# A change to a kernel

A Trainium2 kernel in Tile for eight cores. Each change is traced through the code before it is run; then its result is given, and at the end why.

## The inputs

From the reference program:

~~~python
D_MODEL = 1024
BATCH = 1
SEQ = 1024
DEPTH = 1
ATTN_WIDTH = D_MODEL // 2
ATTN_HEAD_DIM = 64
ATTN_QK_DIM = ATTN_HEAD_DIM // 2
ATTN_HEADS = ATTN_WIDTH // ATTN_HEAD_DIM
POOL_WIDTH = D_MODEL // 4
POOL_WINDOWS = (2, 4, 8, 16)
POOL_GROUPS = len(POOL_WINDOWS)
POOL_GROUP_DIM = POOL_WIDTH // POOL_GROUPS
CONV_WIDTH = D_MODEL // 4
CONV_GROUPS = 4
CONV_K = 3
MIX_WIDTH = ATTN_WIDTH + POOL_WIDTH + CONV_WIDTH
IN_WIDTH = 3 * ATTN_WIDTH + POOL_WIDTH + 3 * CONV_WIDTH
D_FF = ((8 * D_MODEL // 3 + 255) // 256) * 256
Q_BLOCK = 128
EPS = 1e-6
kernel_name = "hymba_style_diffattn_pool_shortconv_encoder"
_drawn_inputs = setup_float32
def setup_float32(seed: int = 0) -> dict:
    key = jax.random.key(0)
    ks = jax.random.split(key, 20)
    f32 = jnp.float32
    n = lambda k, shape, s: jax.random.normal(k, shape, f32) * s
    return {
        "x": n(ks[0], (BATCH, SEQ, D_MODEL), 1.0),
        "c": n(ks[1], (BATCH, D_MODEL), 1.0),
        "w_ada": n(ks[2], (DEPTH, D_MODEL, 6 * D_MODEL), D_MODEL ** -0.5),
        "b_ada": n(ks[3], (DEPTH, 6 * D_MODEL), 0.02),
        "g_mix": 1.0 + n(ks[4], (DEPTH, D_MODEL), 0.1),
        "w_in": n(ks[5], (DEPTH, D_MODEL, IN_WIDTH), D_MODEL ** -0.5),
        "lambda_q1": n(ks[6], (DEPTH, ATTN_QK_DIM), 0.1),
        "lambda_k1": n(ks[7], (DEPTH, ATTN_QK_DIM), 0.1),
        "lambda_q2": n(ks[8], (DEPTH, ATTN_QK_DIM), 0.1),
        "lambda_k2": n(ks[9], (DEPTH, ATTN_QK_DIM), 0.1),
        "g_subln": 1.0 + n(ks[10], (DEPTH, ATTN_WIDTH), 0.1),
        "w_pool": n(ks[11], (DEPTH, POOL_GROUPS, POOL_GROUP_DIM, POOL_GROUP_DIM), POOL_GROUP_DIM ** -0.5),
        "pool_scale": 1.0 + n(ks[12], (DEPTH, POOL_WIDTH), 0.1),
        "conv_w": n(ks[13], (DEPTH, CONV_K, CONV_WIDTH), 0.5),
        "w_out": n(ks[14], (DEPTH, MIX_WIDTH, D_MODEL), MIX_WIDTH ** -0.5),
        "g_ffn": 1.0 + n(ks[15], (DEPTH, D_MODEL), 0.1),
        "w_gate_up": n(ks[16], (DEPTH, D_MODEL, 2 * D_FF), D_MODEL ** -0.5),
        "w_down": n(ks[17], (DEPTH, D_FF, D_MODEL), D_FF ** -0.5),
        "g_final": 1.0 + n(ks[18], (D_MODEL,), 0.1),
    }
def setup_float32(seed=0):
    import zlib
    import numpy as np
    out = dict(_drawn_inputs(seed))
    spreads = {}
    factors = {'lambda_q1': 8.0, 'lambda_k1': 8.0, 'lambda_q2': 6.15, 'lambda_k2': 8.0}
    for name, (base, spread) in spreads.items():
        noise = np.random.default_rng([zlib.crc32(name.encode()), seed]).standard_normal(out[name].shape)
        drawn = base * np.exp(spread * noise) if base else spread * noise
        out[name] = __import__('jax').numpy.asarray(drawn.astype(out[name].dtype))
    for name, factor in factors.items():
        out[name] = (out[name] * factor).astype(out[name].dtype)
    return out
def setup_inputs():
    return {k: jnp.asarray(v).astype(jnp.bfloat16) for k, v in setup_float32(0).items()}
~~~

## The kernel

This version passes the check below. Parts that the changes do not touch are left out, as marked.

~~~python
import contextlib
import numpy as np
import ml_dtypes
from concourse import bass, mybir
from concourse.libnrt import PhysicalAddress, logical_to_physical_core_id
from concourse.replica_groups import get_dma_mask_from_physical
BF = mybir.dt.bfloat16
F32 = mybir.dt.float32
AF = mybir.ActivationFunctionType
ALU = mybir.AluOpType
AX = mybir.AxisListType
ds = bass.ds
EPS = 1e-6
LAMBDA_INIT = 0.2
QSCALE = 32 ** -0.5
GROUPS = [list(range(8))]
A8 = ("core_a", "core_b", "hbm")
def input_shard_spec():
    return {
        "x": (None, A8, None),
        "c": (None, A8),
        "w_ada": (None, A8, None),
        "g_subln": (None, A8),
    }
# ... lines 25 to 29 left out
    aug = np.zeros((8, 5, 4, 1024))
# ... lines 31 to 50 left out
        aug=aug.astype(bf), ct=ct.astype(bf),
        ident=np.eye(128).astype(bf), edge=edge.astype(np.float32),
    )
def kernel(tc, ins, outs):
    with contextlib.ExitStack() as es:
        _body(tc, ins, outs, es)
def _body(tc, ins, outs, es):
    nc = tc.nc
    T = {k: nc.inline_tensor(v, name="tab_" + k) for k, v in _tables().items()}
# ... lines 60 to 62 left out
    PE, ACT, DVE, POOL, SP = nc.tensor, nc.scalar, nc.vector, nc.gpsimd, nc.sync
    SYNC = mybir.DependencyInfo(mybir.DependencyClass.Sync, mybir.DependencyReason.DATA)
# ... lines 65 to 71 left out
    attn = contextlib.ExitStack()
    at_ = attn.enter_context(tc.sbuf_pool(name="at_", bufs=1, side="right"))
    es.enter_context(tc.manual_schedule())
    ACT.preload_act_table_set("natural_log_exp_and_others")
    wz = per.tile([128, 512], BF, name="wz")
    DVE.memset(wz[:], 0.0)
    xo = per.tile([128, 1024], BF, name="xo")
    SP.dma_start(out=xo[:], in_=x)
    crow = per.tile([1, 128], BF, name="crow")
    SP.dma_start(out=crow[:], in_=ins["c"][:, :])
    ident = per.tile([128, 128], BF, name="ident")
    SP.dma_start(out=ident[:], in_=T["ident"][:, :])
    wa = ea.tile([128, 48, 128], BF, name="wa")
    adav = w_ada.rearrange("p (m c) -> p m c", c=128)
    SP.dma_start(out=wa[:, 0:16, :], in_=adav[:, 0:16, :])
    pid = SP.partition_id()
    pid_g = POOL.partition_id()
    G = ea.tile([128, 2, 10, 512], BF, name="G")
    Gv = G[:].rearrange("p a r (j c) -> p a r j c", c=128)
    for a in range(2):
        POOL.memset(Gv[:, a, 0, :, 120:128], 0.0)
        POOL.memset(Gv[:, a, 9, :, 0:8], 0.0)
    sm = per.tile([72, 128], BF, name="sm")
    for (o, n, src) in ((0, 48, ins["b_ada"][0]), (48, 8, ins["g_mix"][0]), (56, 8, ins["g_ffn"][0]),
                        (64, 6, ins["conv_w"][0].rearrange("k c -> (k c)")), (70, 2, ins["pool_scale"][0])):
        POOL.dma_start(out=sm[o:o + n, :], in_=src.rearrange("(a p) -> a p", p=128))
    wbd = mid.tile([128, 2, 128], BF, name="wbd")
    POOL.memset(wbd[:], 0.0)
    QK = at_.tile([128, 4, 1024], BF, name="QK")
    DVE.memset(QK[:].rearrange("p a b -> p (a b)").bitcast(F32), 0.0)
    wr = ea.tile([128, 8, 192], BF, name="wr")
    for s in range(3):
        SP.dma_start(out=wr[:, :, s * 64:(s + 1) * 64],
                     in_=w_in[:, ds(pid * 64 + s * 512, 64)].rearrange("(j p) c -> p j c", p=128))
    for p in range(2):
        SP.dma_start(out=QK[64 + 32 * p:69 + 32 * p, p:p + 3], in_=T["aug"][ds(pid, 1), :, p:p + 3, :].rearrange("o a b c -> (o a) b c"))
    CT = at_.tile([128, 128], BF, name="CT")
    SP.dma_start(out=CT[:], in_=T["ct"][ds(pid, 1)].rearrange("o a c -> (o a) c"))
    lv = per.tile([128, 4, 32], BF, name="lv")
    for i, nm in enumerate(("lambda_q1", "lambda_k1", "lambda_q2", "lambda_k2")):
        SP.dma_start(out=lv[:, i, :], in_=ins[nm][0].partition_broadcast(128))
    gb = per.tile([128, 64], BF, name="gb")
    SP.dma_start(out=gb[:], in_=ins["g_subln"][0].partition_broadcast(128))
    edge = mid.tile([128, 258], F32, name="edge")
    SP.dma_start(out=edge[:], in_=T["edge"][ds(pid, 1)].rearrange("o a b -> (o a) b"))
    for g in range(4):
        b = 64 * (g % 2)
        SP.dma_start(out=wbd[b:b + 64, g // 2, b:b + 64], in_=ins["w_pool"][0, g])
    bulk, issued = [], []
    wpc = wpo.tile([128, 8, 1024], BF, name="wpc", offset=0)
    wo = wpo.tile([128, 8, 1024], BF, name="wo", offset=16384)
    NT = [(i * 512, 512) for i in range(5)] + [(2560, 256)]
    NF = len(NT)
    gsrc = w_gu.rearrange("(j p) c -> p j c", p=128)
    wg, wd = {}, {}
    for h in range(2):
        bulk.append(lambda h=h: SP.dma_start(out=wa[:, 16 + 16 * h:32 + 16 * h, :], in_=adav[:, 16 + 16 * h:32 + 16 * h, :]))
    for h in range(2):
        bulk.append(lambda h=h: SP.dma_start(out=wpc[:, 4 * h:4 * h + 4, :], in_=w_in[512 * h:512 * h + 512, 1536:2560].rearrange("(j p) c -> p j c", p=128)))
    for h in range(2):
        bulk.append(lambda h=h: SP.dma_start(out=wo[:, 4 * h:4 * h + 4, :], in_=w_out[512 * h:512 * h + 512, :].rearrange("(j p) c -> p j c", p=128)))
    def q_gu(pool, i):
        def go(b, h):
            o, n = NT[i]
            if i not in wg:
                wg[i] = pool().tile([128, 2, 8, n], BF, name=f"wg{i}")
            return SP.dma_start(out=wg[i][:, b, 4 * h:4 * h + 4], in_=gsrc[:, 4 * h:4 * h + 4, 2816 * b + o:2816 * b + o + n])
        for b in range(2):
            for h in range(2):
                bulk.append(lambda b=b, h=h: go(b, h))
    def q_dn(i):
        def go(h):
            o, n = NT[i]
            nj = n // 128
            if i not in wd:
                wd[i] = (pools["late1"].tile([128, nj, 1024], BF, name=f"wd{i}") if i < 4 else
                         wpo.tile([128, nj, 1024], BF, name=f"wd{i}", offset=20480 + 8192 * (i - 4)))
            s = slice(h * nj // 2, (h + 1) * nj // 2)
            return SP.dma_start(out=wd[i][:, s], in_=w_dn[o + s.start * 128:o + s.stop * 128, :].rearrange("(j p) c -> p j c", p=128))
        for h in range(2):
            bulk.append(lambda h=h: go(h))
# ... lines 153 to 158 left out
    gfb = per.tile([128, 1024], BF, name="gfb")
    bulk.append(lambda: SP.dma_start(out=gfb[:], in_=ins["g_final"][:].partition_broadcast(128)))
    def pump(n, after=None):
        for _ in range(min(n, len(bulk))):
            d = bulk.pop(0)()
            if len(issued) >= 3:
                tc.add_manual_dep(d.ins, issued[-3].ins.name, SYNC, reason="pace")
            if after is not None:
                tc.add_manual_dep(d.ins, after.ins.name, SYNC, reason="gate")
                after = None
            issued.append(d)
    eps = per.tile([128, 1], F32, name="eps")
    DVE.memset(eps[:], EPS)
    one11 = per.tile([1, 1], BF, name="one11")
    DVE.memset(one11[:], 1.0)
    vaug = at_.tile([128, 8, 2, 65], BF, name="vaug")
    DVE.memset(vaug[:, :, :, 64:65], 1.0)
    def rsqrt(dst, ss, n, tag, bias=eps):
        ln = wk.tile([128, dst.shape[1]], F32, name="ln", tag="ln" + tag)
        ACT.activation(out=ln[:], in_=ss, func=AF.Ln, bias=bias[:], scale=1.0 / n)
        return ACT.activation(out=dst, in_=ln[:], func=AF.Exp, scale=-0.5)
    xoT = per.tile([128, 8, 128], BF, name="xoT")
    madA = ea.tile([128, 8, 16], F32, name="madA")
    madB = per.tile([128, 8, 32], F32, name="madB")
    mpA = per.tile([128, 16], F32, name="mpA")
    mpB = per.tile([128, 32], F32, name="mpB")
    smT = per.tile([128, 72], F32, name="smT")
    modsA = per.tile([128, 16], F32, name="modsA")
    modsB = per.tile([128, 32], F32, name="modsB")
    A1 = per.tile([128, 8], F32, name="A1")
    A2 = per.tile([128, 8], F32, name="A2")
    sh1b = per.tile([128, 8], BF, name="sh1b")
    ps = es.enter_context(tc.psum_pool(name="ps", bufs=1))
    BK = 2048
    pst = ps.tile([128, 512], F32, name="pst", offset=0)
    tp = [ps.tile([128, 4, 128], BF, name=f"tp{a}", offset=(1 + a) * BK) for a in range(2)]
    smp = ps.tile([128, 72], BF, name="smp", offset=3 * BK)
    pq = [ps.tile([128, 512], F32, name=f"pq{h}", offset=(4 + h) * BK) for h in range(2)]
    pvb = ps.tile([128, 64], F32, name="pvb", offset=3 * BK)
    pv = ps.tile([128, 8, 64], F32, name="pv", offset=7 * BK)
    def warm(pt, n):
        for _ in range(n):
            PE.matmul(pt[:], lhsT=wz[:, 0:128], rhs=wz[:], start=True, stop=True)
    dmy = ps.tile([128, 512], F32, name="dmy", offset=6 * BK)
    warm(dmy, 5)
    PE.matmul(pst[:, 0:1], lhsT=crow[:], rhs=one11[:], start=True, stop=True)
    warm(dmy, 2)
    ce = per.tile([128, 1], F32, name="ce")
    cact = per.tile([128, 1], BF, name="cact")
    ss = per.tile([128, 2], F32, name="ss")
    sst = per.tile([128, 1], F32, name="sst")
    rs = per.tile([128, 1], F32, name="rs")
    junk = wk.tile([128, 1024], BF, name="junk", bufs=1)
    xs = wk.tile([128, 1024], BF, name="xs", bufs=1)
    ACT.activation(out=junk[:, 0:512], in_=xo[:, 0:512], func=AF.Square, accum_out=ss[:, 0:1])
    DVE.scalar_tensor_tensor(out=junk[:, 512:1024], in0=xo[:, 512:1024], scalar=1.0, in1=xo[:, 512:1024],
                             op0=ALU.mult, op1=ALU.mult, accum_out=ss[:, 1:2])
    DVE.tensor_tensor(out=sst[:], in0=ss[:, 0:1], in1=ss[:, 1:2], op=ALU.add)
    rsqrt(rs[:], sst[:], 1024, "x")
    ACT.activation(out=ce[:], in_=pst[:, 0:1], func=AF.Exp, scale=-1.0)
    for h in range(2):
        DVE.tensor_scalar(out=xs[:, h * 512:(h + 1) * 512], in0=xo[:, h * 512:(h + 1) * 512], scalar1=rs[:], scalar2=None, op0=ALU.mult)
    DVE.tensor_scalar(out=ce[:], in0=ce[:], scalar1=1.0, scalar2=None, op0=ALU.add)
    DVE.reciprocal(out=ce[:], in_=ce[:])
    DVE.tensor_tensor(out=cact[:], in0=pst[:, 0:1], in1=ce[:], op=ALU.mult)
    for j in range(8):
        PE.transpose(out=tp[j // 4][:, j % 4, :], in_=xs[:, j * 128:(j + 1) * 128], identity=ident[:])
    for m in range(16):
        PE.matmul(pst[:, 16 + m:17 + m], lhsT=wa[:, m, :], rhs=cact[:], start=True, stop=True)
    warm(dmy, 2)
    PE.transpose(out=smp[:], in_=sm[:], identity=ident[0:72, 0:72])
    warm(dmy, 3)
    DVE.tensor_copy(out=xoT[:, 0:4, :], in_=tp[0][:])
    ACT.copy(out=xoT[:, 4:8, :], in_=tp[1][:])
    DVE.tensor_copy(out=mpA[:], in_=pst[:, 16:32])
    ACT.copy(out=smT[:], in_=smp[:])
# ... lines 235 to 245 left out
    DVE.tensor_reduce(out=modsA[:], in_=madA[:].rearrange("p r m -> p m r"), axis=AX.X, op=ALU.add)
    DVE.tensor_tensor(out=modsA[:], in0=modsA[:], in1=smT[:, 0:16], op=ALU.add)
    DVE.scalar_tensor_tensor(out=A1[:], in0=modsA[:, 8:16], scalar=1.0, in1=smT[:, 48:56], op0=ALU.add, op1=ALU.mult)
    gate = DVE.tensor_copy(out=sh1b[:], in_=modsA[:, 0:8])
    pump(7, after=gate)
    ws = ea.tile([128, 8, 192], BF, name="ws")
# ... lines 252 to 261 left out
    qkb = per.tile([128, 1], F32, name="qkb")
    qkbs = per.tile([128, 1], F32, name="qkbs")
    vb = per.tile([128, 64], F32, name="vb")
    DVE.tensor_copy(out=qkb[:], in_=pst[:, 64:65])
    DVE.tensor_scalar(out=qkbs[:], in0=qkb[:], scalar1=QSCALE, scalar2=None, op0=ALU.mult)
    DVE.tensor_copy(out=vb[:], in_=pvb[:])
    hown = mid.tile([128, 8, 144], BF, name="hown")
    for j in range(8):
        DVE.tensor_scalar(out=hown[:, j, 8:136], in0=xoT[:, j, :], scalar1=A1[:, j:j + 1], scalar2=modsA[:, j:j + 1],
                          op0=ALU.mult, op1=ALU.add)
    lp = per.tile([128, 2, 32], F32, name="lp")
    ls = per.tile([128, 2], F32, name="ls")
    neglam = per.tile([128, 1], F32, name="neglam")
    gbs = per.tile([128, 64], F32, name="gbs")
    lv2 = lv[:].rearrange("p (a b) f -> p a b f", b=2)
    DVE.tensor_tensor(out=lp[:], in0=lv2[:, :, 0, :], in1=lv2[:, :, 1, :], op=ALU.mult)
    DVE.tensor_reduce(out=ls[:], in_=lp[:], axis=AX.X, op=ALU.add)
    def qk(j0, j1, h):
        for j in range(j0, j1):
            last = PE.matmul(pq[h][:], lhsT=ws[:, j, 0:128], rhs=Gv[:, j // 4, 1 + 4 * h:5 + 4 * h, j % 4, :],
                             start=(j == 0), stop=(j == 7), skip_group_check=True)
        return last
    qk(0, 4, 1)
    qk(0, 4, 0)
# ... lines 286 to 289 left out
    halo = mid.tile([128, 8, 2, 8], BF, name="halo")
    for a in range(2):
        js = slice(4 * a, 4 * a + 4)
        POOL.tensor_copy(out=halo[:, js, 0, :], in_=Gv[:, a, ds(pid_g, 1), :, 120:128].rearrange("p o j c -> p (o j) c"))
        POOL.tensor_copy(out=halo[:, js, 1, :], in_=Gv[:, a, ds(pid_g + 2, 1), :, 0:8].rearrange("p o j c -> p (o j) c"))
    hv = halo[:].rearrange("p j s c -> p j (s c)")
    POOL.tensor_tensor(out=hv, in0=hv, in1=A1[:].unsqueeze(2).to_broadcast([128, 8, 16]), op=ALU.mult)
    POOL.tensor_tensor(out=hv, in0=hv, in1=modsA[:, 0:8].unsqueeze(2).to_broadcast([128, 8, 16]), op=ALU.add)
    for e in range(2):
        POOL.tensor_scalar(out=hown[:, :, 136 * e:136 * e + 8], in0=halo[:, :, e, :], scalar1=edge[:, e:e + 1],
                           scalar2=None, op0=ALU.mult)
    for h in (1, 0):
        sl = slice(h * 512, (h + 1) * 512)
        if h == 1:
            ACT.activation(out=QK[0:64, 1, sl], in_=pq[h][64:128, :], func=AF.Identity, bias=qkb[64:128, :])
        else:
            DVE.tensor_scalar(out=QK[0:64, 1, sl], in0=pq[h][64:128, :], scalar1=qkb[64:128, :], scalar2=None, op0=ALU.add)
        for p in range(2):
            R = slice(32 * p, 32 * p + 32)
            ACT.activation(out=QK[R, 3 * p, sl], in_=pq[h][R, :], func=AF.Identity, bias=qkbs[R, :], scale=QSCALE)
            if h == 1 and p == 0:
                ACT.activation(out=ls[:], in_=ls[:], func=AF.Exp)
        POOL.tensor_copy(out=QK[0:64, 2, sl], in_=QK[0:64, 1, sl])
    DVE.scalar_tensor_tensor(out=neglam[:], in0=ls[:, 1:2], scalar=-LAMBDA_INIT, in1=ls[:, 0:1],
                             op0=ALU.add, op1=ALU.subtract)
    DVE.scalar_tensor_tensor(out=vb[:], in0=vb[:], scalar=neglam[:], in1=vb[:], op0=ALU.mult, op1=ALU.add)
    DVE.tensor_scalar(out=gbs[:], in0=gb[:], scalar1=1.0 - LAMBDA_INIT, scalar2=None, op0=ALU.mult)
    def vproj(i0, i1):
        for i in range(i0, i1):
            for j in range(8):
                PE.matmul(pv[:, i, :], lhsT=Gv[:, j // 4, 1 + i, j % 4, :], rhs=ws[:, j, 128:192],
                          start=(j == 0), stop=(j == 7))
    asend = per.tile([128, 8, 64], BF, name="asend")
    arecv = per.tile([128, 8, 64], BF, name="arecv")
    mixT = per.tile([128, 8, 128], BF, name="mixT")
    gt1b = per.tile([128, 1024], BF, name="gt1b")
    gt2b = per.tile([128, 1024], BF, name="gt2b")
    AT = at_.tile([128, 8, 64], F32, name="AT")
    asq = per.tile([128, 8], F32, name="asq")
    ars = per.tile([128, 8], F32, name="ars")
    mT = per.tile([32, 128], BF, name="mT")
    up = mid.tile([128, 2, 144], F32, name="up")
    cv = mid.tile([128, 2, 3, 144], F32, name="cv")
    yc = mid.tile([128, 2, 128], F32, name="yc")
    Stiles = {}
    red = {}
    PT = {}
    def S(t, p, h):
        qt = 7 - t
        if (t, p, h) not in Stiles:
            Stiles[t, p, h] = ps.tile([128, 512], F32, name="S", offset=0, bufs=4)
        s = Stiles[t, p, h]
        qs = slice(qt * 128, (qt + 1) * 128)
        a, b = h * 512, (h + 1) * 512
        d0, d1 = qt * 128, (qt + 1) * 128
        if a < d0:
            e = min(b, d0)
            PE.matmul(s[:, 0:e - a], lhsT=QK[:, 3 * p, qs], rhs=QK[:, 1, a:e], start=True, stop=True)
        if b > d1:
            z = max(a, d1)
            PE.matmul(s[:, z - a:512], lhsT=QK[:, 3 * p, qs], rhs=QK[:, 2, z:b], start=True, stop=True)
        if a <= d0 < b:
            PE.matmul(s[:, d0 - a:d1 - a], lhsT=QK[:, 3 * p, qs], rhs=QK[:, 1, d0:d1], start=True, stop=False)
            PE.matmul(s[:, d0 - a:d1 - a], lhsT=CT[:], rhs=ident[:], start=False, stop=True)
    def mx(t, p, h):
        if t not in red:
            red[t] = wk.tile([128, 2, 2], F32, name="red")
        DVE.tensor_reduce(out=red[t][:, p, h:h + 1], in_=Stiles.pop((t, p, h))[:], axis=AX.X, op=ALU.max)
    nms = {}
    nmt = [at_.tile([128, 33], BF, name=f"nm{b}") for b in range(2)]
    for b in range(2):
        POOL.memset(nmt[b][:], 0.0)
    def nmax(t, p0=0, p1=2):
        nms[t] = nmt[t % 2]
        DVE.tensor_reduce(out=nms[t][:, 32 * p0:32 * p1 - 31:32], in_=red[t][:, p0:p1, :], axis=AX.X, op=ALU.max, negate=True)
    OB = {}
    def ob():
        if not OB:
            OB[0] = ps.tile([128, 512], F32, name="OB", offset=6 * BK)
        return OB[0]
    def mr(t, maps=(0, 1)):
        r, a, b = 64 + 32 * maps[0], 32 * maps[0], 32 * maps[-1] + 1
        PE.matmul(ob()[r:r + b - a, 384:512], lhsT=nms[t][:, a:b], rhs=ident[:], start=True, stop=True)
    def mrc(t, maps=(0, 1)):
        qt = 7 - t
        for p in maps:
            r = 64 + 32 * p
            ACT.copy(out=QK[r:r + 1, 3 * p, qt * 128:(qt + 1) * 128], in_=ob()[r:r + 1, 384:512])
    ST = {}
    def st(t, g, maps=(0, 1)):
        qt = 7 - t
        qs = slice(qt * 128, (qt + 1) * 128)
        for p in maps:
            ST[t, g, p] = ps.tile([128, 4, 128], F32, name="ST", offset=4 * BK, bufs=2)
            for ki in range(4):
                kt = 4 * g + ki
                ks = slice(kt * 128, (kt + 1) * 128)
                PE.matmul(ST[t, g, p][:, ki, :], lhsT=QK[:, 2 if kt > qt else 1, ks], rhs=QK[:, 3 * p, qs],
                          start=True, stop=(kt != qt))
                if kt == qt:
                    PE.matmul(ST[t, g, p][:, ki, :], lhsT=ident[:], rhs=CT[:], start=False, stop=True)
    def ex(t, g, maps=(0, 1)):
        if t not in PT:
            PT[t] = at_.tile([128, 2, 8, 128], BF, name="PT", bufs=2)
        for p in maps:
            ACT.activation(out=PT[t][:, p, 4 * g:4 * g + 4, :], in_=ST.pop((t, g, p))[:], func=AF.Exp)
    def pvm(t):
        o = 192 * (t % 2)
        for p in range(2):
            for kt in range(8):
                PE.matmul(ob()[:, o + 65 * p:o + 65 * p + 65], lhsT=PT[t][:, p, kt, :], rhs=vaug[:, kt, p, :],
                          start=(kt == 0), stop=(kt == 7))
        PT.pop(t)
    OS = {}
    def oc(t):
        o = 192 * (t % 2)
        OS[t] = wk.tile([128, 2, 65], F32, name="OS", bufs=3)
        ACT.copy(out=OS[t][:].rearrange("q p c -> q (p c)"), in_=ob()[:, o:o + 130])
    def comb(t):
        O = OS.pop(t)[:] if t < 7 else OS.pop(t)
        rc = wk.tile([128, 2], F32, name="rc")
        DVE.reciprocal(out=rc[:], in_=O[:, :, 64])
        yield
        tt = wk.tile([128, 64], F32, name="tt")
        DVE.scalar_tensor_tensor(out=tt[:], in0=O[:, 0, 0:64], scalar=rc[:, 0:1], in1=vb[:], op0=ALU.mult, op1=ALU.add)
        yield
        DVE.scalar_tensor_tensor(out=AT[:, t, :], in0=O[:, 1, 0:64], scalar=rc[:, 1:2], in1=tt[:], op0=ALU.mult, op1=ALU.add)
        yield
        jk = wk.tile([128, 64], F32, name="jk")
        DVE.scalar_tensor_tensor(out=jk[:], in0=AT[:, t, :], scalar=1.0, in1=AT[:, t, :], op0=ALU.mult, op1=ALU.mult,
                                 accum_out=asq[:, t:t + 1])
        yield
    SQ = at_.tile([128, 6, 64], F32, name="SQ")
    def comb_pool(t):
        O = OS.pop(t)
        rc = wk.tile([128, 2], F32, name="rc")
        DVE.reciprocal(out=rc[:], in_=O[:, :, 64])
        POOL.tensor_scalar(out=AT[:, t, :], in0=O[:, 0, 0:64], scalar1=rc[:, 0:1], scalar2=None, op0=ALU.mult)
        v = wk.tile([128, 64], F32, name="cmb")
        POOL.tensor_scalar(out=v[:], in0=O[:, 1, 0:64], scalar1=rc[:, 1:2], scalar2=None, op0=ALU.mult)
        POOL.tensor_tensor(out=v[:], in0=v[:], in1=vb[:], op=ALU.add)
        POOL.tensor_tensor(out=AT[:, t, :], in0=AT[:, t, :], in1=v[:], op=ALU.add)
        POOL.tensor_tensor(out=SQ[:, t, :], in0=AT[:, t, :], in1=AT[:, t, :], op=ALU.mult)
    def squares(t0, t1):
        DVE.tensor_reduce(out=asq[:, t0:t1], in_=SQ[:, t0:t1, :], axis=AX.X, op=ALU.add)
    def subln(t0, t1):
        rsqrt(ars[:, t0:t1], asq[:, t0:t1], 64, "a")
        for t in range(t0, t1):
            DVE.scalar_tensor_tensor(out=asend[:, 7 - t, :], in0=AT[:, t, :], scalar=ars[:, t:t + 1],
                                     in1=gbs[:], op0=ALU.mult, op1=ALU.mult)
    def misc(dt=F32, n=512):
        return ps.tile([128, n], dt, name="misc", offset=7 * BK)
    def f_ada():
        pt = misc()
        for m in range(32):
            PE.matmul(pt[:, m:m + 1], lhsT=wa[:, 16 + m, :], rhs=cact[:], start=True, stop=True)
        yield
        ACT.copy(out=mpB[:], in_=pt[:, 0:32])
        with tc.collective(replica_groups=GROUPS, shared_outs=[madB[:]], sems=1) as cc:
            inc = cc.remote_dma_broadcast_einops(madB[:], mpB[:], remote_sem=cc.sems[0], repeat="R p f -> S p R f")
            cc.wait_inc(cc.sems[0], inc, acquire=[madB[:]])
    def f_mods():
        DVE.tensor_reduce(out=modsB[:], in_=madB[:].rearrange("p r m -> p m r"), axis=AX.X, op=ALU.add)
        DVE.tensor_tensor(out=modsB[:], in0=modsB[:], in1=smT[:, 16:48], op=ALU.add)
        DVE.scalar_tensor_tensor(out=A2[:], in0=modsB[:, 16:24], scalar=1.0, in1=smT[:, 56:64], op0=ALU.add, op1=ALU.mult)
        mb = wk.tile([128, 32], BF, name="mb")
        DVE.tensor_copy(out=mb[:], in_=modsB[:])
        pt = misc(BF, 128)
        PE.transpose(out=pt[0:32, :], in_=mb[:], identity=ident[:])
        yield
        ACT.copy(out=mT[:], in_=pt[0:32, :])
    def f_row(m0, dst, h):
        pt = misc()
        for jj in range(4):
            m = m0 + 4 * h + jj
            PE.matmul(pt[:, jj * 128:(jj + 1) * 128], lhsT=ident[0:32, m:m + 1].to_broadcast([32, 128]), rhs=mT[:],
                      start=True, stop=True)
        yield
        ACT.copy(out=dst[:, h * 512:(h + 1) * 512], in_=pt[:])
    def f_pc(m, dst, then=None):
        pt = misc()
        for j in range(8):
            PE.matmul(pt[:, 0:144], lhsT=wpc[:, j, m * 128:(m + 1) * 128], rhs=hown[:, j, :], start=(j == 0), stop=(j == 7))
        yield
        ACT.copy(out=dst, in_=pt[:, 0:144])
        if then:
            then()
    s2t = mid.tile([128, 2, 143], F32, name="s2t")
    s4t = mid.tile([128, 2, 141], F32, name="s4t")
    s8t = mid.tile([128, 137], F32, name="s8t")
    s16t = mid.tile([128, 129], F32, name="s16t")
    dT = mid.tile([128, 2, 128], BF, name="dT")
    def f_pool():
        POOL.tensor_tensor(out=s2t[:], in0=up[:, :, 0:143], in1=up[:, :, 1:144], op=ALU.add)
        POOL.tensor_tensor(out=s4t[:], in0=s2t[:, :, 0:141], in1=s2t[:, :, 2:143], op=ALU.add)
        POOL.tensor_tensor(out=s8t[:], in0=s4t[:, 1, 0:137], in1=s4t[:, 1, 4:141], op=ALU.add)
        POOL.tensor_tensor(out=s16t[:], in0=s8t[:, 0:129], in1=s8t[:, 8:137], op=ALU.add)
        tot = [s2t[0:64, 0, 7:135], s4t[64:128, 0, 6:134], s8t[0:64, 4:132], s16t[64:128, 0:128]]
        for g in range(4):
            P = slice(64 * (g % 2), 64 * (g % 2) + 64)
            m_ = wk.tile([128, 128], F32, name="m_")
            c0 = 2 + 128 * (g // 2)
            POOL.tensor_tensor(out=m_[P, :], in0=tot[g], in1=edge[P, c0:c0 + 128], op=ALU.mult)
            POOL.tensor_tensor(out=dT[P, g // 2, :], in0=m_[P, :], in1=up[P, g // 2, 8:136], op=ALU.subtract)
    def conv():
        u = wk.tile([128, 2, 144], F32, name="u", bufs=1)
        DVE.tensor_tensor(out=u[:], in0=cv[:, :, 1, :], in1=cv[:, :, 0, :], op=ALU.mult)
        for t in range(2):
            DVE.tensor_scalar(out=yc[:, t, :], in0=u[:, t, 7:135], scalar1=smT[:, 64 + t:65 + t], scalar2=None, op0=ALU.mult)
        for k in (1, 2):
            for t in range(2):
                DVE.scalar_tensor_tensor(out=yc[:, t, :], in0=u[:, t, 7 + k:135 + k], scalar=smT[:, 64 + 2 * k + t:65 + 2 * k + t],
                                         in1=yc[:, t, :], op0=ALU.mult, op1=ALU.add)
        DVE.tensor_tensor(out=mixT[:, 6:8, :], in0=yc[:], in1=cv[:, :, 2, 8:136], op=ALU.mult)
    def f_wbd():
        pt = misc()
        for t in range(2):
            PE.matmul(pt[:, t * 128:(t + 1) * 128], lhsT=wbd[:, t, :], rhs=dT[:, t, :], start=True, stop=True)
        yield
        for t in range(2):
            ACT.activation(out=mixT[:, 4 + t, :], in_=pt[:, t * 128:(t + 1) * 128], func=AF.Copy, scale=smT[:, 70 + t:71 + t])
    pcv = {}
    def pcm(t, n):
        if t not in pcv:
            pcv[t] = ps.tile([128, 3, 144], F32, name=f"pcv{t}", offset=(3 + 2 * t) * BK)
        m = (6, 4, 2)[n] + t
        for j in range(8):
            PE.matmul(pcv[t][:, n, :], lhsT=wpc[:, j, m * 128:(m + 1) * 128], rhs=hown[:, j, :], start=(j == 0), stop=(j == 7))
    fillB = {0: f_ada(), 3: f_mods(), 4: f_row(0, gt1b, 0), 5: f_row(0, gt1b, 1)}
    fillA = {1: f_pc(0, up[:, 0, :]), 2: f_pc(1, up[:, 1, :], f_pool)}
    blocks = ((0, 1), (1, 1), (0, 0), (1, 0))
    vproj(0, 3)
    S(0, 0, 1)
    S(0, 0, 0)
    vproj(3, 5)
    S(0, 1, 1)
    S(0, 1, 0)
    vproj(5, 8)
    ACT.copy(out=vaug[:, :, 0, 0:64], in_=pv[:])
    ACT.activation(out=vaug[:, :, 1, 0:64], in_=pv[:], func=AF.Copy, scale=neglam[:])
    for p in range(2):
        mx(0, p, 1)
        mx(0, p, 0)
        nmax(0, p, p + 1)
    mr(0, (0,))
    mrc(0, (0,))
    for b in blocks[0:2]:
        S(1, *b)
    st(0, 0, (0,))
    ex(0, 0, (0,))
    mr(0, (1,))
    mrc(0, (1,))
    for b in blocks[2:4]:
        S(1, *b)
    st(0, 0, (1,))
    ex(0, 0, (1,))
    def scale_out(j, eng=DVE):
        eng.tensor_tensor(out=wo[:, j, :], in0=wo[:, j, :], in1=gt1b[:], op=ALU.mult)
    none = iter(())
    fa = none
    for t in range(8):
        if t > 0:
            st(t, 0)
        if t < 7:
            for b in blocks:
                mx(t + 1, *b)
            nmax(t + 1)
        for _ in fa:
            pass
        if t > 0:
            ex(t, 0)
            pvm(t - 1)
            oc(t - 1)
        if t < 6:
            S(t + 2, *blocks[0])
            S(t + 2, *blocks[1])
        if t < 7:
            mr(t + 1)
            mrc(t + 1)
        st(t, 1)
        if 1 < t < 7:
            comb_pool(t - 2)
        for k in {6: (4, 5)}.get(t, ()):
            scale_out(k)
        ex(t, 1)
        if t == 6:
            for k in (2, 3):
                scale_out(k, POOL)
        fb = fillB.get(t, none)
        next(fb, None)
        if t < 6:
            S(t + 2, *blocks[2])
            S(t + 2, *blocks[3])
        for _ in fb:
            pass
        if t == 1:
            early.close()
            pools["late1"] = es.enter_context(tc.sbuf_pool(name="late1", bufs=1, reuse_waits="tile"))
            pump(12)
        if t == 6:
# ... lines 590 to 593 left out
            pcm(0, 0)
        fa = fillA.get(t, none)
        next(fa, None)
    PARTS = ((0, 512), (512, 256), (768, 256))
    py = [ps.tile([128, w], F32, name=f"py{h}", offset=h * BK) for h, (c, w) in enumerate(PARTS)]
    def out_proj(lhs, rhs, h, start=False, stop=False):
        c, w = PARTS[h]
        PE.matmul(py[h][:], lhsT=lhs, rhs=rhs[:, c:c + w], start=start, stop=stop, skip_group_check=True)
    pcm(0, 1)
    scale_out(0)
    for _ in comb(6):
        pass
    squares(4, 5)
    rsqrt(ars[:, 4:7], asq[:, 4:7], 64, "a")
    pvm(7)
    OS[7] = OB[0][:, 192:322].rearrange("q (p c) -> q p c", p=2)
    for _ in comb(7):
        pass
    rsqrt(ars[:, 7:8], asq[:, 7:8], 64, "a")
# ... lines 613 to 620 left out
    for h in range(3):
        out_proj(ident[:], xo, h, start=True)
    attn.close()
    pools["late2"] = es.enter_context(tc.sbuf_pool(name="late2", bufs=1, side="right", reuse_waits="tile"))
    with tc.collective(replica_groups=GROUPS, shared_outs=[arecv[:]], sems=1) as cc:
        inc = cc.remote_dma_broadcast_einops(arecv[:], asend[:], remote_sem=cc.sems[0], rearrange="R p S f -> S p R f")
        cc.wait_inc(cc.sems[0], inc, acquire=[arecv[:]])
    h2T = xoT
    pa = ps.tile([128, 4, 128], BF, name="pa", offset=4 * BK)
    dm = ps.tile([128, 512], F32, name="dmy2", offset=4 * BK)
    prow = [ps.tile([128, 512], F32, name=f"prow{h}", offset=(5 + h) * BK) for h in range(2)]
    av = arecv[:].rearrange("p r f -> p (r f)")
    pump(100, after=sent)
    for t in range(2):
        ACT.copy(out=cv[:, t], in_=pcv[t][:])
    scale_out(6, POOL)
    scale_out(1)
    scale_out(7)
    conv()
    s1v = per.tile([128, 3], F32, name="s1v")
# ... lines 641 to 643 left out
        PE.transpose(out=pa[:, j, :], in_=av[:, j * 128:(j + 1) * 128], identity=ident[:])
# ... lines 645 to 647 left out
        ACT.copy(out=mixT[:, j:j + 2, :], in_=pa[:, j:j + 2, :])
    for h in range(3):
        for j in (0, 1, 2, 3, 7, 6):
            out_proj(mixT[:, j, :], wo[:, j, :], h, stop=(j == 6))
        jk2 = wk.tile([128, 1024], BF, name="junk", bufs=1)
# ... lines 653 to 655 left out
        for jj in range(4):
# ... lines 657 to 659 left out
    x1h = wpo.tile([128, 1024], BF, name="x1h", offset=0)
    pre = per.tile([128, 2], F32, name="pre")
    r1 = per.tile([128, 1], F32, name="r1")
    dr = per.tile([128, 128], BF, name="dr")
    def fold(sv):
        DVE.tensor_tensor(out=pre[:, 0:1], in0=sv[:, 0:1], in1=sv[:, 1:2], op=ALU.add)
        DVE.tensor_scalar(out=pre[:, 1:2], in0=pre[:, 0:1], scalar1=1.0 / 1024, scalar2=EPS, op0=ALU.mult, op1=ALU.add)
    DVE.tensor_copy(out=x1h[:, 0:512], in_=py[0][:])
    fold(s1v)
    DVE.tensor_copy(out=x1h[:, 512:768], in_=py[1][:])
    DVE.tensor_copy(out=x1h[:, 768:1024], in_=py[2][:])
# ... lines 671 to 673 left out
    pa2 = [ps.tile([128, 4, 128], F32, name=f"pa2{b}", offset=(3 + 4 * b) * BK) for b in range(2)]
# ... lines 675 to 686 left out
        DVE.tensor_copy(out=gt2b[:, h * 512:(h + 1) * 512], in_=prow[h][:])
    ACT.preload_act_table_set("silu_and_others")
    pgu = [[ps.tile([128, 4, 128], F32, name=f"pgu{b}{i}", offset=(4 + 2 * i + b) * BK) for b in range(2)] for i in range(2)]
    pd = py
    aT = {}
    def gateup(i):
# ... lines 693 to 700 left out
        sg = wk.tile([128, 4, 128], F32, name="sg")
        ACT.activation(out=sg[:, 0:nj], in_=t[0][:, 0:nj], func=AF.Silu)
        aT[i] = wk.tile([128, 4, 128], BF, name="aT", bufs=3)
        for k in {2: (0,), 3: (1, 2), 4: (3,), 5: (4, 5)}.get(i, ()):
            scale_dn(k)
        DVE.tensor_tensor(out=aT[i][:, 0:nj], in0=t[1][:, 0:nj], in1=sg[:, 0:nj], op=ALU.mult)
    def scale_dn(i):
        nj = NT[i][1] // 128
        for a in range(0, nj, 2):
            DVE.tensor_tensor(out=wd[i][:, a:a + 2], in0=wd[i][:, a:a + 2],
                              in1=gt2b[:].unsqueeze(1).to_broadcast([128, 2, 1024]), op=ALU.mult)
    def down(i, h):
        c, w = PARTS[h]
        nj = NT[i][1] // 128
        for j in range(nj):
            PE.matmul(pd[h][:], lhsT=aT[i][:, j, :], rhs=wd[i][:, j, c:c + w],
                      start=False, stop=(i == NF - 1 and j == nj - 1), skip_group_check=True)
# ... lines 718 to 723 left out
    ev = [wpo.tile([128, 7, 256], BF, name=f"ev{q}", offset=4096 * q) for q in range(4)]
    evs = wpo.tile([128, 4, 256], BF, name="evs", offset=16384)
    xg = [gt1b[:].bitcast(F32), mixT[:].rearrange("p a b -> p (a b)").bitcast(F32)]
    s2v = per.tile([128, 3], F32, name="s2v")
    for h, (c, w) in enumerate(PARTS):
        down(NF - 2, h)
        down(NF - 1, h)
        jk2 = wk.tile([128, 1024], BF, name="junk", bufs=1)
# ... lines 732 to 734 left out
    r2 = per.tile([128, 1], F32, name="r2")
# ... lines 736 to 738 left out
    DVE.tensor_tensor(out=xg[1][:, 256:512], in0=pd[2][:], in1=gfb[:, c:c + w], op=ALU.mult)
# ... lines 740 to 760 left out
        SP.dma_start(out=out[0:128, q * 256:q * 256 + 512].rearrange("p (q f) -> p q f", q=2), in_=evs[:, q:q + 2, :], cond=(pid == 0))
    for q in range(4):
        SP.dma_start(out=out[128:1024, q * 256:(q + 1) * 256].rearrange("(r p) f -> p r f", p=128), in_=ev[q][:], cond=(pid == 0))
~~~

## The check

Each version is built for the chip and then run in the instruction-level simulator with its race detector on. The run must end, and the outputs must be finite and agree with the reference within bounds. A version can fail by a data race, a semaphore race, a deadlock, NaN or inf, wrong values, a read of memory that it has not written, or a refusal by the build. The simulator fills memory that was never written with NaN and refuses most reads of bytes that still belong to an earlier tile. Tile gives a tile its slot at its first write; tiles of one tag take their slots in the order in which the code first writes them, while other ready work may be reordered; a deadlock over slots is found when the kernel is built. The race detector takes semaphore waits and drains, with what follows from them, as order. Queue order serves between TensorE's matmuls and transposes, except in the row-tile case below; on another engine it does not order a compute instruction's write after an earlier compute instruction's read, whatever the distance. It also counts as data races, when nothing orders them, two engines on one PSUM bank and 32-partition quadrant, reads included; two matmuls from different row tiles of one tiling mode into one bank and quadrant; and two Pool instructions in which different Q7 cores both read or both write the same 16 partitions, the cores being counted from each operand's start partition. A wait on an engine's compute instruction covers its earlier compute instructions. Most reads of SBUF or PSUM bytes last written under another tensor's name are refused, padding included.

## Change 1, to the kernel above

~~~diff
--- before.py
+++ after.py
@@ -97,14 +97,14 @@
         POOL.dma_start(out=sm[o:o + n, :], in_=src.rearrange("(a p) -> a p", p=128))
     wbd = mid.tile([128, 2, 128], BF, name="wbd")
     POOL.memset(wbd[:], 0.0)
-    QK = at_.tile([128, 4, 1024], BF, name="QK")
-    DVE.memset(QK[:].rearrange("p a b -> p (a b)").bitcast(F32), 0.0)
+    QK = at_.tile([128, 3, 1024], BF, name="QK")
+    KR = [slice(64 * p, 64 * p + 37) for p in range(2)]
     wr = ea.tile([128, 8, 192], BF, name="wr")
     for s in range(3):
         SP.dma_start(out=wr[:, :, s * 64:(s + 1) * 64],
                      in_=w_in[:, ds(pid * 64 + s * 512, 64)].rearrange("(j p) c -> p j c", p=128))
     for p in range(2):
-        SP.dma_start(out=QK[64 + 32 * p:69 + 32 * p, p:p + 3], in_=T["aug"][ds(pid, 1), :, p:p + 3, :].rearrange("o a b c -> (o a) b c"))
+        SP.dma_start(out=QK[64 * p + 32:64 * p + 37, :], in_=T["aug"][ds(pid, 1), :, 0:3, :].rearrange("o a b c -> (o a) b c"))
     CT = at_.tile([128, 128], BF, name="CT")
     SP.dma_start(out=CT[:], in_=T["ct"][ds(pid, 1)].rearrange("o a c -> (o a) c"))
     lv = per.tile([128, 4, 32], BF, name="lv")
@@ -195,11 +195,11 @@
     smp = ps.tile([128, 72], BF, name="smp", offset=3 * BK)
     pq = [ps.tile([128, 512], F32, name=f"pq{h}", offset=(4 + h) * BK) for h in range(2)]
     pvb = ps.tile([128, 64], F32, name="pvb", offset=3 * BK)
-    pv = ps.tile([128, 8, 64], F32, name="pv", offset=7 * BK)
+    pv = ps.tile([128, 8, 64], F32, name="pv", offset=6 * BK)
     def warm(pt, n):
         for _ in range(n):
             PE.matmul(pt[:], lhsT=wz[:, 0:128], rhs=wz[:], start=True, stop=True)
-    dmy = ps.tile([128, 512], F32, name="dmy", offset=6 * BK)
+    dmy = ps.tile([128, 512], F32, name="dmy", offset=7 * BK)
     warm(dmy, 5)
     PE.matmul(pst[:, 0:1], lhsT=crow[:], rhs=one11[:], start=True, stop=True)
     warm(dmy, 2)
@@ -300,16 +300,17 @@
                            scalar2=None, op0=ALU.mult)
     for h in (1, 0):
         sl = slice(h * 512, (h + 1) * 512)
+        for p in range(2):
+            D, RK, RQ = slice(64 * p, 64 * p + 32), slice(64 + 32 * p, 96 + 32 * p), slice(32 * p, 32 * p + 32)
+            if p == 0:
+                ACT.activation(out=QK[D, 1, sl], in_=pq[h][RK, :], func=AF.Identity, bias=qkb[RK, :])
+                ACT.activation(out=QK[D, 0, sl], in_=pq[h][RQ, :], func=AF.Identity, bias=qkbs[RQ, :], scale=QSCALE)
+            else:
+                DVE.tensor_scalar(out=QK[D, 1, sl], in0=pq[h][RK, :], scalar1=qkb[RK, :], scalar2=None, op0=ALU.add)
+                DVE.tensor_scalar(out=QK[D, 0, sl], in0=pq[h][RQ, :], scalar1=QSCALE, scalar2=qkbs[RQ, :], op0=ALU.mult, op1=ALU.add)
+            POOL.tensor_copy(out=QK[D, 2, sl], in_=QK[D, 1, sl])
         if h == 1:
-            ACT.activation(out=QK[0:64, 1, sl], in_=pq[h][64:128, :], func=AF.Identity, bias=qkb[64:128, :])
-        else:
-            DVE.tensor_scalar(out=QK[0:64, 1, sl], in0=pq[h][64:128, :], scalar1=qkb[64:128, :], scalar2=None, op0=ALU.add)
-        for p in range(2):
-            R = slice(32 * p, 32 * p + 32)
-            ACT.activation(out=QK[R, 3 * p, sl], in_=pq[h][R, :], func=AF.Identity, bias=qkbs[R, :], scale=QSCALE)
-            if h == 1 and p == 0:
-                ACT.activation(out=ls[:], in_=ls[:], func=AF.Exp)
-        POOL.tensor_copy(out=QK[0:64, 2, sl], in_=QK[0:64, 1, sl])
+            ACT.activation(out=ls[:], in_=ls[:], func=AF.Exp)
     DVE.scalar_tensor_tensor(out=neglam[:], in0=ls[:, 1:2], scalar=-LAMBDA_INIT, in1=ls[:, 0:1],
                              op0=ALU.add, op1=ALU.subtract)
     DVE.scalar_tensor_tensor(out=vb[:], in0=vb[:], scalar=neglam[:], in1=vb[:], op0=ALU.mult, op1=ALU.add)
@@ -334,59 +335,59 @@
     Stiles = {}
     red = {}
     PT = {}
-    def S(t, p, h):
+    def S(t, h):
         qt = 7 - t
-        if (t, p, h) not in Stiles:
-            Stiles[t, p, h] = ps.tile([128, 512], F32, name="S", offset=0, bufs=4)
-        s = Stiles[t, p, h]
+        s = Stiles[t, h] = ps.tile([128, 2, 512], F32, name="S", offset=0, bufs=2)
         qs = slice(qt * 128, (qt + 1) * 128)
         a, b = h * 512, (h + 1) * 512
         d0, d1 = qt * 128, (qt + 1) * 128
-        if a < d0:
-            e = min(b, d0)
-            PE.matmul(s[:, 0:e - a], lhsT=QK[:, 3 * p, qs], rhs=QK[:, 1, a:e], start=True, stop=True)
-        if b > d1:
-            z = max(a, d1)
-            PE.matmul(s[:, z - a:512], lhsT=QK[:, 3 * p, qs], rhs=QK[:, 2, z:b], start=True, stop=True)
-        if a <= d0 < b:
-            PE.matmul(s[:, d0 - a:d1 - a], lhsT=QK[:, 3 * p, qs], rhs=QK[:, 1, d0:d1], start=True, stop=False)
-            PE.matmul(s[:, d0 - a:d1 - a], lhsT=CT[:], rhs=ident[:], start=False, stop=True)
-    def mx(t, p, h):
+        e, z = min(b, d0), max(a, d1)
+        diag = a <= d0 < b
+        for k0, k1, slot, dg in ((a, e, 1, False), (z, b, 2, False), (d0, d1 if diag else d0, 1, True)):
+            if k0 < k1:
+                for p in range(2):
+                    PE.matmul(s[:, p, k0 - a:k1 - a], lhsT=QK[KR[p], 0, qs], rhs=QK[KR[p], slot, k0:k1], start=True, stop=not dg)
+        if diag:
+            for p in range(2):
+                PE.matmul(s[:, p, d0 - a:d1 - a], lhsT=CT[:], rhs=ident[:], start=False, stop=True)
+    def mx(t, h, maps=slice(0, 2)):
         if t not in red:
             red[t] = wk.tile([128, 2, 2], F32, name="red")
-        DVE.tensor_reduce(out=red[t][:, p, h:h + 1], in_=Stiles.pop((t, p, h))[:], axis=AX.X, op=ALU.max)
+        DVE.tensor_reduce(out=red[t][:, maps, h], in_=Stiles[t, h][:, maps], axis=AX.X, op=ALU.max)
     nms = {}
-    nmt = [at_.tile([128, 33], BF, name=f"nm{b}") for b in range(2)]
+    nmt = [at_.tile([128, 97], BF, name=f"nm{b}") for b in range(2)]
     for b in range(2):
         POOL.memset(nmt[b][:], 0.0)
     def nmax(t, p0=0, p1=2):
         nms[t] = nmt[t % 2]
-        DVE.tensor_reduce(out=nms[t][:, 32 * p0:32 * p1 - 31:32], in_=red[t][:, p0:p1, :], axis=AX.X, op=ALU.max, negate=True)
+        DVE.tensor_reduce(out=nms[t][:, 32 + 64 * p0:64 * p1 - 31:64], in_=red[t][:, p0:p1, :], axis=AX.X, op=ALU.max, negate=True)
     OB = {}
     def ob():
         if not OB:
-            OB[0] = ps.tile([128, 512], F32, name="OB", offset=6 * BK)
+            OB[0] = ps.tile([128, 512], F32, name="OB", offset=7 * BK)
         return OB[0]
     def mr(t, maps=(0, 1)):
-        r, a, b = 64 + 32 * maps[0], 32 * maps[0], 32 * maps[-1] + 1
-        PE.matmul(ob()[r:r + b - a, 384:512], lhsT=nms[t][:, a:b], rhs=ident[:], start=True, stop=True)
+        m = 97 if 1 in maps else 33
+        PE.matmul(ob()[0:m, 0:128], lhsT=nms[t][:, 0:m], rhs=ident[:], start=True, stop=True)
     def mrc(t, maps=(0, 1)):
         qt = 7 - t
         for p in maps:
-            r = 64 + 32 * p
-            ACT.copy(out=QK[r:r + 1, 3 * p, qt * 128:(qt + 1) * 128], in_=ob()[r:r + 1, 384:512])
+            r = 64 * p + 32
+            ACT.copy(out=QK[r:r + 1, 0, qt * 128:(qt + 1) * 128], in_=ob()[r:r + 1, 0:128])
     ST = {}
     def st(t, g, maps=(0, 1)):
         qt = 7 - t
         qs = slice(qt * 128, (qt + 1) * 128)
         for p in maps:
-            ST[t, g, p] = ps.tile([128, 4, 128], F32, name="ST", offset=4 * BK, bufs=2)
-            for ki in range(4):
-                kt = 4 * g + ki
-                ks = slice(kt * 128, (kt + 1) * 128)
-                PE.matmul(ST[t, g, p][:, ki, :], lhsT=QK[:, 2 if kt > qt else 1, ks], rhs=QK[:, 3 * p, qs],
+            ST[t, g, p] = ps.tile([128, 4, 128], F32, name="ST", offset=4 * BK, bufs=3)
+        for ki in range(4):
+            kt = 4 * g + ki
+            ks = slice(kt * 128, (kt + 1) * 128)
+            for p in maps:
+                PE.matmul(ST[t, g, p][:, ki, :], lhsT=QK[KR[p], 2 if kt > qt else 1, ks], rhs=QK[KR[p], 0, qs],
                           start=True, stop=(kt != qt))
-                if kt == qt:
+            if kt == qt:
+                for p in maps:
                     PE.matmul(ST[t, g, p][:, ki, :], lhsT=ident[:], rhs=CT[:], start=False, stop=True)
     def ex(t, g, maps=(0, 1)):
         if t not in PT:
@@ -394,7 +395,7 @@
         for p in maps:
             ACT.activation(out=PT[t][:, p, 4 * g:4 * g + 4, :], in_=ST.pop((t, g, p))[:], func=AF.Exp)
     def pvm(t):
-        o = 192 * (t % 2)
+        o = 0
         for p in range(2):
             for kt in range(8):
                 PE.matmul(ob()[:, o + 65 * p:o + 65 * p + 65], lhsT=PT[t][:, p, kt, :], rhs=vaug[:, kt, p, :],
@@ -402,7 +403,7 @@
         PT.pop(t)
     OS = {}
     def oc(t):
-        o = 192 * (t % 2)
+        o = 0
         OS[t] = wk.tile([128, 2, 65], F32, name="OS", bufs=3)
         ACT.copy(out=OS[t][:].rearrange("q p c -> q (p c)"), in_=ob()[:, o:o + 130])
     def comb(t):
@@ -437,14 +438,17 @@
         for t in range(t0, t1):
             DVE.scalar_tensor_tensor(out=asend[:, 7 - t, :], in0=AT[:, t, :], scalar=ars[:, t:t + 1],
                                      in1=gbs[:], op0=ALU.mult, op1=ALU.mult)
-    def misc(dt=F32, n=512):
-        return ps.tile([128, n], dt, name="misc", offset=7 * BK)
-    def f_ada():
-        pt = misc()
-        for m in range(32):
-            PE.matmul(pt[:, m:m + 1], lhsT=wa[:, 16 + m, :], rhs=cact[:], start=True, stop=True)
-        yield
-        ACT.copy(out=mpB[:], in_=pt[:, 0:32])
+    def misc(dt=F32, n=256):
+        t = ob()[:, 256:512]
+        return (t.bitcast(dt) if dt == BF else t)[:, 0:n]
+    pada = {}
+    def ada(m0, m1):
+        if not pada:
+            pada[0] = misc()
+        for m in range(m0, m1):
+            PE.matmul(pada[0][:, m:m + 1], lhsT=wa[:, 16 + m, :], rhs=cact[:], start=True, stop=True)
+    def ada_send():
+        ACT.copy(out=mpB[:], in_=pada[0][:, 0:32])
         with tc.collective(replica_groups=GROUPS, shared_outs=[madB[:]], sems=1) as cc:
             inc = cc.remote_dma_broadcast_einops(madB[:], mpB[:], remote_sem=cc.sems[0], repeat="R p f -> S p R f")
             cc.wait_inc(cc.sems[0], inc, acquire=[madB[:]])
@@ -460,12 +464,12 @@
         ACT.copy(out=mT[:], in_=pt[0:32, :])
     def f_row(m0, dst, h):
         pt = misc()
-        for jj in range(4):
-            m = m0 + 4 * h + jj
+        for jj in range(2):
+            m = m0 + 2 * h + jj
             PE.matmul(pt[:, jj * 128:(jj + 1) * 128], lhsT=ident[0:32, m:m + 1].to_broadcast([32, 128]), rhs=mT[:],
                       start=True, stop=True)
         yield
-        ACT.copy(out=dst[:, h * 512:(h + 1) * 512], in_=pt[:])
+        ACT.copy(out=dst[:, h * 256:(h + 1) * 256], in_=pt[:])
     def f_pc(m, dst, then=None):
         pt = misc()
         for j in range(8):
@@ -515,32 +519,28 @@
         m = (6, 4, 2)[n] + t
         for j in range(8):
             PE.matmul(pcv[t][:, n, :], lhsT=wpc[:, j, m * 128:(m + 1) * 128], rhs=hown[:, j, :], start=(j == 0), stop=(j == 7))
-    fillB = {0: f_ada(), 3: f_mods(), 4: f_row(0, gt1b, 0), 5: f_row(0, gt1b, 1)}
-    fillA = {1: f_pc(0, up[:, 0, :]), 2: f_pc(1, up[:, 1, :], f_pool)}
-    blocks = ((0, 1), (1, 1), (0, 0), (1, 0))
+    fillB = {4: f_mods(), 5: f_row(0, gt1b, 0), 6: f_row(0, gt1b, 1)}
+    fillA = {3: f_pc(0, up[:, 0, :]), 4: f_pc(1, up[:, 1, :], f_pool), 5: f_row(0, gt1b, 2), 6: f_row(0, gt1b, 3)}
     vproj(0, 3)
-    S(0, 0, 1)
-    S(0, 0, 0)
+    S(0, 1)
     vproj(3, 5)
-    S(0, 1, 1)
-    S(0, 1, 0)
+    S(0, 0)
     vproj(5, 8)
     ACT.copy(out=vaug[:, :, 0, 0:64], in_=pv[:])
     ACT.activation(out=vaug[:, :, 1, 0:64], in_=pv[:], func=AF.Copy, scale=neglam[:])
     for p in range(2):
-        mx(0, p, 1)
-        mx(0, p, 0)
+        mx(0, 1, slice(p, p + 1))
+        mx(0, 0, slice(p, p + 1))
         nmax(0, p, p + 1)
     mr(0, (0,))
     mrc(0, (0,))
-    for b in blocks[0:2]:
-        S(1, *b)
     st(0, 0, (0,))
     ex(0, 0, (0,))
+    S(1, 1)
+    ada(0, 16)
     mr(0, (1,))
     mrc(0, (1,))
-    for b in blocks[2:4]:
-        S(1, *b)
+    S(1, 0)
     st(0, 0, (1,))
     ex(0, 0, (1,))
     def scale_out(j, eng=DVE):
@@ -551,8 +551,8 @@
         if t > 0:
             st(t, 0)
         if t < 7:
-            for b in blocks:
-                mx(t + 1, *b)
+            mx(t + 1, 1)
+            mx(t + 1, 0)
             nmax(t + 1)
         for _ in fa:
             pass
@@ -561,25 +561,26 @@
             pvm(t - 1)
             oc(t - 1)
         if t < 6:
-            S(t + 2, *blocks[0])
-            S(t + 2, *blocks[1])
+            S(t + 2, 1)
+        if t == 0:
+            ada(16, 32)
+            ada_send()
         if t < 7:
             mr(t + 1)
             mrc(t + 1)
         st(t, 1)
         if 1 < t < 7:
             comb_pool(t - 2)
-        for k in {6: (4, 5)}.get(t, ()):
+        for k in {7: (4, 5)}.get(t, ()):
             scale_out(k)
         ex(t, 1)
-        if t == 6:
+        if t == 7:
             for k in (2, 3):
                 scale_out(k, POOL)
         fb = fillB.get(t, none)
         next(fb, None)
         if t < 6:
-            S(t + 2, *blocks[2])
-            S(t + 2, *blocks[3])
+            S(t + 2, 0)
         for _ in fb:
             pass
         if t == 1:
@@ -606,7 +607,7 @@
     squares(4, 5)
     rsqrt(ars[:, 4:7], asq[:, 4:7], 64, "a")
     pvm(7)
-    OS[7] = OB[0][:, 192:322].rearrange("q (p c) -> q p c", p=2)
+    OS[7] = OB[0][:, 0:130].rearrange("q (p c) -> q p c", p=2)
     for _ in comb(7):
         pass
     rsqrt(ars[:, 7:8], asq[:, 7:8], 64, "a")
~~~

### Trace

1. Hunks in order.
   - QK goes from 4 slots to 3, its memset is removed, `KR[p]` is rows 0:37 and 64:101, and the aug DMAs move to rows 32:37 and 96:101.
   - `pv` moves to bank 6 and `dmy` to bank 7.
   - The evacuation of `pq` is split by map between ACT and DVE, with Pool copies of 32 rows.
   - `S` becomes a two-bank tile, bufs=2; `mx` and `nmax` are re-indexed; `nmt` has 97 columns; OB moves to bank 7; `mr` and `mrc` use rows 32 and 96; `ST` has bufs=3 in banks 4–6.
   - `pvm` and `oc` use offset 0; `misc` is OB columns 256:512; `ada` is split; `f_row` writes 256 columns.
   - The prologue, fill schedule, `scale_out` times and `OS[7]` follow.

2. Does a matmul now read QK bytes nobody wrote? Only `S` and `st` read QK as matmul operands in the printed code, through `KR[p]`. For p=0, rows 0:32 come from ACT (slots 0, 1) and Pool (slot 2), and rows 32:37 from the DMA. For p=1, rows 64:96 come from DVE and Pool, and rows 96:101 from the DMA. The source is `[5,3,1024]`, the same shape as the target. Rows 37:64 and 101:128 stay unwritten and unread. The memset is not needed.

3. Are the rows the right ones? Before, K map 0 was pq rows 64:96 and map 1 rows 96:128, which `RK` gives; Q was 0:32 and 32:64, which `RQ` gives. DVE computes `pq*QSCALE + qkbs`, and `qkbs` is `qkb*QSCALE`, so it equals the ACT form. The K aug slots 1 and 2 are the same tables as before. Map 1's Q aug used table slot 3 and now uses slot 0. The fill of `_tables` is partly left out, so equality of slots 0 and 3 is not visible. Both maps already share the K tables and CT, which fits one bias for both, but does not prove it.

4. Do ACT and DVE collide on `pq[h]`? ACT reads quadrants 2 and 0, DVE quadrants 3 and 1. The Trainium skill's PSUM page allows different quadrants of one bank at the same time. DVE has one PSUM tensor input and a pointer scalar, which is legal. No collision.

5. Pool copies with start 64: Q7 core 0 then serves partitions 64:80, while a full operation uses core 4 there. The preceding `hown` operations and the following `nmt` memsets are full-width. Do they touch the same bytes? No: hown, halo and nmt are other tiles, and the four QK copies have disjoint bytes. Under a reading that counts partitions alone, the unchanged `f_pool` already has `dT[64:128]` followed by full-width `comb_pool` operations with no printed data dependency between them, so that reading does not match the version that passes. Whether an ordering is added by the builder is not visible; a residual risk remains.

6. Row tiles: K=37 at starts 0 and 64 gives two 64-row tiles. Do both write one bank? In `S`, p selects `s[:, p]`, 512 fp32, exactly one 2 KiB bank: slot 0 is banks 0 and 1, slot 1 banks 2 and 3; each bank always sees one map. In `ST` the slots rotate: `st(0,0,(0,))` bank 4, `(1,)` bank 5, `st(0,1)` banks 6 and 4, `st(1,0)` banks 5 and 6. Bank 4 changes from map 0 to map 1, but `ex(0,0,(0,))` on ACT must read the old tile first, so a wait on ACT lies between. The two maps of one `st` are in different banks.

7. Accumulation over the diagonal: in `S` the diagonal piece is last, start=True, stop=False, then CT with start=False. Only the other bank's matmul comes between. `st` does the same for each ki. CT's matmul uses all 128 rows, a different tiling mode, and MATMULs complete in program order by the tensor engine page. The bits it adds on are set. The sums hold.

8. `mr`: `nmax` steps 32:97:64, columns 32 and 96; for p=1 alone 96:97. The prologue's `mr(0,(0,))` takes M=33, the later one M=97; outputs start at partition 0. Columns other than 32 and 96 are memset. `mrc` moves row 32 to QK row 32 and row 96 to row 96, aug row 0 of each map, as before. `red` gets `[128,n]` from `[128,n,512]`. Shapes agree.

9. Bank 7 under OB: columns 0:130 serve `mr` and `pvm`, 256:512 `misc`. At trip t=1: `pvm(0)` writes, `oc(0)` reads, `mr(2)` writes, `mrc(2)` reads; each overwrite depends on the ACT read in the same tile. A start=True clears bits of the bank, not data, so `ada(0,16)` at columns 256:272 survives `mr(0,(1,))` until `ada_send` reads 32 columns. Every multi-step group (`pvm`, `f_pc`) is contiguous on PE. `f_pc` needs 144 columns, `f_wbd` 256, the BF transpose 128 of 512: all fit.

10. Slots and deadlock: `S(1,1)` takes slot 0 after both `mx(0,1,...)`, issued before it. `S(2,1)` follows `mx(1,1)`, `S(2,0)` follows `mx(1,0)`. `st(t,1)` needs one slot released by `ex(t,0)`, issued earlier. Bank 6 waits for the two ACT reads of `pv`, also earlier. The last `S` is at t=5, read at t=6, so `pcv[0]` at bank 3 can follow. No cycle.

11. gt1b: `f_row` h=0 (t=5), h=2 (t=5 into 6), h=1 (t=6), h=3 (t=6 into 7) give m 0..7 and columns 0:1024. `mT` is written at t=4. At t=7 the pending fill finishes before `scale_out(4..5)` and Pool's 2, 3. `ada_send` runs at t=0, before `early.close()` and before `f_mods` at t=4. `OS[7]` reads 0:130, where `pvm(7)` writes.

12. Space shrinks: QK loses 2 KiB per partition, `nmt` gains 256 bytes. The forecast is a pass. The riskiest new access is the paired row-tile write in `S` and `st`; `s[:, p, ...]` and the separate `ST` tiles close it by bank. The remaining doubts are the unseen aug slot 3 and the Pool copies starting at 64.

Verdict before the run: it passes the check (chance of passing: 77 in 100).

### Result

The version passed the check.

## Why change 1 passed

A near version read memory that it had not written, or went out of bounds:

~~~text
concourse.bass_interp.WorkerFailure: Worker process crashed during simulation: 1 (exit code 1), 2 (exit code 1), 3 (exit code 1), 4 (exit code 1), 5 (exit code 1), 6 (exit code 1), 7 (exit code 1), 8 (exit code 1)
Worker 1 raised RuntimeError: Attempt to read data for sbuf tensor gt1b_375 (id: 59) accessed memory that's partially uninitialized
(The other workers' errors are in this exception's `raised`, and on stderr.)
~~~

From that version to this one:

~~~diff
--- before.py
+++ after.py
@@ -572,8 +572,8 @@
         if 1 < t < 7:
             comb_pool(t - 2)
-        for k in {6: (4, 5)}.get(t, ()):
+        for k in {7: (4, 5)}.get(t, ()):
             scale_out(k)
         ex(t, 1)
-        if t == 6:
+        if t == 7:
             for k in (2, 3):
                 scale_out(k, POOL)
~~~

`gt1b` is where the near version broke. Change 1 writes it in quarters, `dst[:, h * 256:(h + 1) * 256]`, and spreads them over `fillB` and `fillA`. Quarter 0 is written in trip 5. Quarter 2 starts at the end of trip 5 and is copied in trip 6 by `for _ in fa`. Quarter 1 comes from `fillB` in trip 6, after `ex(t, 1)`. Quarter 3 starts at the end of trip 6 and is copied in trip 7.

`scale_out` multiplies by all 1024 columns of `gt1b`. The near version kept it in trip 6, where only columns 0:256 and 512:768 had been written; 256:512 and 768:1024 had not. Its message, `gt1b_375` "partially uninitialized", fits that. It does not name the reader, but the two versions differ only in the trip of these `scale_out` calls, so the reader is one of those in trip 6.

In this version `for k in {7: (4, 5)}` and `if t == 7:` place these calls after trip 7's `for _ in fa`, which copies the last quarter. Tile orders a read only after writes the code has already issued, so the place in the code decides. The rule comes from the check and the message: a version can fail by a read of bytes never written, as the near version did at `scale_out`'s read of `gt1b`. The simulator pass settles nothing about the chip.

The trace in hindsight. The forecast was right. Step 11 decided it: it placed the four `f_row` quarters by trip and saw that "the pending fill finishes before `scale_out(4..5)` and Pool's 2, 3". That is the order the near version lacked. Step 12 instead called the paired row tiles the riskiest access; the near run failed at `gt1b`.

No step misreads the code, but one inference in step 5 does not follow.

Step 3 rested on the partly left-out `_tables`: the pass shows that map 1's move from aug slot 3 to slot 0 keeps the values within the bounds. Step 5 left the Pool copies starting at partition 64 open; this check reported no race there, and no chip run is shown. Its rejection of the reading by partitions does not follow: the check names the same 16 partitions, not the same bytes, and `f_pool` may pass because an order that is not printed lies between its operations and `comb_pool`.

To carry over. When a change splits one write of a buffer into pieces issued in different loop trips, list the trip in which each piece is copied out and check that every full-width read comes after the last one in the code.
